# A change to a kernel

A Trainium2 kernel in Tile. Each change is traced through the code before it is run; then its result is given, and at the end why.

## The inputs

From the reference program:

~~~python
D_MODEL = 1024
BATCH = 1
SEQ = 512
DEPTH = 2
N_EVEN = (DEPTH + 1) // 2
N_ODD = DEPTH // 2
EPS = 1e-6
NEG = -1e30
TINY = 1e-30
Q_BLOCK = 128
D_FF = 2816
NUM_BUCKETS = 32
MAX_DISTANCE = 2048
N_BIAS_COLS = 16
MLA_HEADS = 8
MLA_Q_RANK = 256
MLA_KV_RANK = 128
MLA_NOPE = 64
MLA_ROPE = 32
MLA_V = 64
MLA_QK_DIM = MLA_NOPE + MLA_ROPE
ROPE_THETA = 10000.0
DIL_PATTERNS = ((128, 1), (512, 4), (2048, 16))
DIL_HEADS_PER_GROUP = 4
DIL_HEADS = DIL_HEADS_PER_GROUP * len(DIL_PATTERNS)
DIL_HEAD_DIM = 64
DIL_BIAS_COL0 = 0
SWA_HEADS = 8
SWA_KV_HEADS = 2
SWA_HEAD_DIM = 64
SWA_WINDOW = 128
SWA_BIAS_COL0 = 0
NSA_HEADS = 8
NSA_KV_HEADS = 2
NSA_HEAD_DIM = 64
NSA_CMP_LEN = 32
NSA_CMP_STRIDE = 16
NSA_CMP_HIDDEN = 128
NSA_SLC_BLOCK = 64
NSA_TOP_N = 16
NSA_WINDOW = 512
NSA_FORCE = 1e6
NSA_BIAS_COL0 = 8
AB_MLA_COLS = MLA_Q_RANK + MLA_KV_RANK + MLA_ROPE
AB_DIL_COLS = 3 * DIL_HEADS * DIL_HEAD_DIM
AB_IN = AB_MLA_COLS + AB_DIL_COLS
CD_IN = CD_SWA_COLS + CD_NSA_COLS
~~~

The reference program's inputs, by name, type and shape:

~~~text
x: float32 [1, 512, 1024]
rel_bias: float32 [32, 16]
ffn1_norm: float32 [2, 1024]
ffn1_w_gate: float32 [2, 1024, 2816]
ffn1_w_up: float32 [2, 1024, 2816]
ffn1_w_down: float32 [2, 2816, 1024]
mix_norm: float32 [2, 1024]
ffn2_norm: float32 [2, 1024]
ffn2_w_gate: float32 [2, 1024, 2816]
ffn2_w_up: float32 [2, 1024, 2816]
ffn2_w_down: float32 [2, 2816, 1024]
ab_w_in: float32 [1, 1024, 2720]
mla_q_a_norm: float32 [1, 256]
mla_w_q_b: float32 [1, 256, 768]
mla_kv_a_norm: float32 [1, 128]
mla_w_kv_b: float32 [1, 128, 1024]
mla_q_norm: float32 [1, 96]
mla_k_norm: float32 [1, 96]
dil_q_norm: float32 [1, 64]
dil_k_norm: float32 [1, 64]
ab_w_out: float32 [1, 768, 1024]
cd_w_in: float32 [1, 1024, 2072]
swa_q_norm: float32 [1, 64]
swa_k_norm: float32 [1, 64]
swa_sinks: float32 [1, 8]
nsa_q_norm: float32 [1, 64]
nsa_k_norm: float32 [1, 3, 64]
nsa_cmp_pos: float32 [1, 2, 32, 64]
nsa_cmp_w1: float32 [1, 2, 2048, 128]
nsa_cmp_w2: float32 [1, 2, 128, 64]
cd_w_out: float32 [1, 1024, 1024]
~~~

## The kernel

This version passes the check below. Parts that the changes do not touch are left out, as marked.

~~~python
import math
from contextlib import ExitStack
import numpy as np
import concourse.bass as bass
import concourse.tile as tile
from concourse import mybir
F32 = mybir.dt.float32
F32R = mybir.dt.float32r
I32 = mybir.dt.int32
AF = mybir.ActivationFunctionType
OP = mybir.AluOpType
AX = mybir.AxisListType
T = 512
D = 1024
KT = D // 128
FF = 2816
NF = FF // 128
HF = NF // 2
EPS = 1e-6
CONSTS = ("perm", "imask", "cs", "rgain", "lgain", "dgain", "mgain", "sgain", "ngain", "sinks", "cpos", "cw2", "cbig", "cok")
NORMS = 6
NB, NCOL = 32, 16
BIG = 1e30
EDGES = list(range(1, 17)) + [math.ceil(16 * 128 ** (k / 16)) for k in range(1, 16)]
FAMS = {"F0": (256, (0, 4), 1, 0, 128, 1),
        "F1": (128, (4, 8), 4, 0, 127, 1),
        "F2": (128, (8, 12), 4, 0, 124, 4),
        "F3": (256, (0, 8), 1, 0, 127, 1),
        "F4": (512, (8, 16), 1, 0, 511, 1)}
UNITS = {"x": 8, "xm": 16, "z": 26, "o": 8, "qk": 4, "e": 9, "t": 3, "h": 2, "b": 5}
BANKS = {"s": 2, "t": 2, "o": 1, "q": 1, "f": 2}
TERMS = ((0, 0), (1, 0), (0, 1))
ORDER0 = """a10 p0 a00 a01 a11 a20 a03 a21 h0 !a13 p1 s10 a02 !h1 !h2 !h3 h4 !s00 a12 a23 s02 !h5 !s11 a22 !h6
            !s12 s01 h7 !o00 o01 o10 !o11"""
SCALE_F, SCALE_D, SCALE_T, SCALE_W = "vgvg", "gavv", "ggav", "avgv"
SQUARE = "ggva"
PARTS0 = [1, 0], [3, 4, 5, 2]
ORDER1 = """c q0 C n S0 q1 !v D0 s00 u0 !s01 !u1 W0 s02 s03 w00 !S1 !W1 w01 w02 !w03 s10 !D1 s11 !w10 w11 s12
            !s13 w12 w13"""
PARTS1 = [5, 4], [2, 6], [1, 0, 3, 7]
def nat(x, i):
    return x[:, i * 128:(i + 1) * 128]
def res(x, i):
    return x.rearrange("p (s a) -> p a s", a=4)[:, i, :]
class Trunk:
    def __init__(self, ctx, tc, A):
        self.tc, self.nc, self.A = tc, tc.nc, A
        self.pu = ctx.enter_context(tc.tile_pool(name="pu", bufs=1))
        self.pw = ctx.enter_context(tc.tile_pool(name="pw", bufs=1))
        self.pc = ctx.enter_context(tc.tile_pool(name="pc", bufs=1))
        self.sm = ctx.enter_context(tc.tile_pool(name="sm", bufs=1))
        self.pd = ctx.enter_context(tc.tile_pool(name="pd", bufs=1, space=bass.MemoryType.DRAM))
        self.pp = ctx.enter_context(tc.tile_pool(name="pp", bufs=1, space=bass.MemoryType.PSUM))
        nc, c = self.nc, self.pc
        self.on = {"v": nc.vector, "g": nc.gpsimd}
        self.gn = c.tile([128, NORMS, KT], F32, name="gn")
        nc.sync.dma_start(self.gn, A["gains"])
        self.ones = c.tile([128, 128], F32, name="ones")
        nc.vector.memset(self.ones, 1.0)
        self.onesr = c.tile([128, 128], F32R, name="onesr")
        nc.vector.tensor_copy(self.onesr, self.ones)
    def load_consts(self):
        for n in CONSTS:
            t = self.pc.tile(list(self.A[n].shape), F32, name=n)
            setattr(self, n, t)
            self.nc.sync.dma_start(t, self.A[n])
    def consts(self):
        nc, c = self.nc, self.pc
        self.identr = c.tile([128, 128], F32R, name="identr")
        nc.vector.tensor_copy(self.identr, self.ident)
        for t, v in ((self.dgain, -0.125), (self.mgain, -96 ** -0.5)):
            nc.vector.tensor_scalar(t[:, 0:1], t[:, 0:1], t[:, 1:2], v, OP.mult, OP.mult)
        for t, k in ((self.sgain, 1), (self.ngain, 3)):
            for j in range(1, k + 1):
                nc.vector.tensor_scalar(t[:, j:j + 1], t[:, j:j + 1], t[:, 0:1], -0.125, OP.mult, OP.mult)
        nc.vector.tensor_scalar(self.sinks[:, 1], self.sinks[:, 0], -1.0, None, OP.mult)
    def u(self, tag, name, dt=F32):
        return self.pu.tile([128, 512], dt, name=name, tag=tag, bufs=UNITS[tag])
    def ps(self, tag, name, dt=F32):
        return self.pp.tile([128, 512], dt, name=name, tag=tag, bufs=BANKS[tag])
    def small(self, shape, name, bufs=2):
        return self.sm.tile(shape, F32, name=name, tag=name, bufs=bufs)
    def mid(self, shape, name):
        return self.sm.tile(shape, F32, name=name, tag="mid", bufs=4)
    def ahead(self, mark):
        return self.tc.high_priority(offset=self.tc.cur_priority - mark)
    def emit(self, order, steps):
        mark = self.mark = self.tc.cur_priority
        for name in order.split():
            step, *args = steps[name.strip("!")[0]], *map(int, name.strip("!")[1:])
            if name[0] == "!":
                with self.ahead(mark):
                    step(*args)
            else:
                step(*args)
    def load(self, src):
        a, b = src.shape[1:]
        raw = self.pw.tile([128, a * b], F32, name="raw", tag="raw", bufs=3)
        self.nc.sync.dma_start(raw, src.rearrange("p a b -> p (a b)"))
        return raw
    def weight_parts(self, n):
        return (self.pw.tile([128, n], F32R, name="w" + t, tag="w" + t, bufs=2) for t in ("hi", "lo"))
    def weight(self, src):
        a, b = src.shape[1:]
        raw = self.load(src)
        hi, lo = self.weight_parts(a * b)
        with self.tc.high_priority(offset=1000):
            self.split(raw, hi, lo)
        return tuple(t.rearrange("p (a b) -> p a b", a=a) for t in (hi, lo))
    def parts(self, src):
        raw, r = self.load(src), []
        n = src.shape[2]
        for i in range(src.shape[1]):
            h, l = (self.u("e", "wp", F32R)[:, :n] for _ in range(2))
            self.split(raw[:, i * n:i * n + n], h, l)
            r.append((h, l))
        return r
    def weights(self, src, per):
        r = []
        for a0 in range(0, src.shape[1], per):
            a1 = min(a0 + per, src.shape[1])
            h, l = self.weight(src[:, a0:a1])
            r += [(h[:, i], l[:, i]) for i in range(a1 - a0)]
        return r
    def mm3(self, p, terms):
        for n, (w, x) in enumerate(terms):
            self.nc.tensor.matmul(p, lhsT=w, rhs=x, start=n == 0, stop=n == len(terms) - 1)
    def split(self, src, hi, lo, scale=None):
        nc = self.nc
        if scale is None:
            nc.scalar.copy(hi, src)
            nc.vector.tensor_tensor(lo, src, hi.bitcast(F32), OP.subtract)
        else:
            nc.scalar.activation(hi, src, AF.Copy, scale=scale)
            nc.vector.scalar_tensor_tensor(lo, src, scale, hi.bitcast(F32), OP.mult, OP.subtract)
    def norm_tile(self, j, d, spill=False, squares=True):
        nc = self.nc
        x = self.x[d]
        if spill:
            nc.sync.dma_start(self.xd[d], x)
        hi, lo = self.u("xm", "xh", F32R), self.u("xm", "xl", F32R)
        self.split(x, hi, lo, self.gn[:, j, d:d + 1])
        self.xg.append((hi, lo))
        if squares:
            self.squares(d)
    def squares(self, d):
        nc, x = self.nc, self.x[d]
        if d == 0:
            self.sq = self.u("z", "sqa")
            nc.scalar.activation(self.sq, x, AF.Square)
        else:
            t = self.u("z", "sqt")
            nc.scalar.activation(t, x, AF.Square)
            nc.gpsimd.tensor_tensor(self.sq, self.sq, t, OP.add)
    def norm_scale(self, *sels):
        nc = self.nc
        sels = sels or (nat,)
        p, n = self.ps("q", "pss"), 4 * len(sels)
        for k in range(n):
            nc.tensor.matmul(p[:, k:k + 1], lhsT=sels[k // 4](self.sq, k % 4), rhs=self.ones[:, 0:1],
                             start=True, stop=True)
        r = self.small([128, n], "rms%d" % n)
        self.rsq(r, p[:, 0:n], D)
        return r
    def rsq(self, r, ss, n, s=None):
        nc = self.nc
        m = self.small(list(r.shape), "rsm")
        if s is None:
            nc.vector.tensor_scalar(m, ss, 1.0 / n, EPS, OP.mult, OP.add)
            self.rsqrt(r, m)
            return
        by = lambda x: x.rearrange("p (a b) -> p a b", a=4)
        sb = s[:, :, None].to_broadcast([128, 4, r.shape[1] // 4])
        nc.vector.tensor_tensor(by(m), by(ss), sb, OP.mult)
# ... lines 175 to 178 left out
    def rsqrt(self, r, m, t=None):
        nc = self.nc
        t = self.small(list(r.shape), "rst") if t is None else t
        nc.vector.tensor_scalar(r.bitcast(I32), m.bitcast(I32), -0.5, float(0x5F3759DF), OP.mult, OP.add)
        for _ in range(3):
            nc.vector.tensor_tensor(t, r, r, OP.mult)
            nc.vector.scalar_tensor_tensor(t, t, -0.5, m, OP.mult, OP.mult)
            nc.vector.scalar_tensor_tensor(r, t, 1.5, r, OP.add, OP.mult)
    def norm_wide(self):
        nc = self.nc
        h, l = self.u("z", "sqh", F32R), self.u("z", "sql", F32R)
        self.split(self.sq, h, l)
        p = self.ps("q", "pss")
        self.mm3(p, [(self.onesr, h), (self.onesr, l)])
        rb, m, t = (self.u("z", "rb") for _ in range(3))
        nc.vector.tensor_scalar(m, p, 1.0 / D, EPS, OP.mult, OP.add)
        self.rsqrt(rb, m, t)
        return rb
    def norm_narrow(self):
        nc = self.nc
        r = self.norm_scale()
        dg = self.u("z", "dg")
        for i in range(4):
            nc.vector.tensor_scalar(dg[:, i * 128:(i + 1) * 128], self.ident, r[:, i:i + 1], None, OP.mult)
        p = self.ps("q", "prb")
        nc.tensor.matmul(p, lhsT=self.ones, rhs=dg, start=True, stop=True)
        rb = self.u("z", "rb")
        nc.scalar.copy(rb, p)
        return rb
    def ffn(self, li, nj, out=None, setup=None, spill=False, w0=None):
# ... lines 209 to 211 left out
        self.xg = []
        atags = ["o"] * 8 + ["e"] * 9 + ["b"] * 3 + ["qk"] * 2
        for half in range(2):
            a = []
            for f in range(half * HF, (half + 1) * HF):
                w = w0 if f == 0 and w0 else self.weights(gu[f], 4)
                ps = self.ps("s", "pg"), self.ps("t", "pu")
                for n, p in enumerate(ps):
                    self.mm3(p, [(w[k][x][:, n * 128:n * 128 + 128], xg[k][y]) for k in range(KT) for x, y in TERMS])
                    if (f, n) == ((1, 0) if w0 else (0, 1)):
                        rb = self.norm_narrow() if w0 else self.norm_wide()
                    if (f, n) == (1, 0):
                        self.gated(a, first, rb, atags)
# ... lines 225 to 228 left out
                if setup and f > 1:
                    next(setup, None)
            for d in range(KT):
                w = self.weights(dn[half, d], 6)
                p = self.ps("f", "py")
# ... lines 234 to 240 left out
    def gated(self, a, ps, rb, atags):
        nc = self.nc
        tg, tu = self.u("t", "tg"), self.u("t", "tu")
        nc.vector.tensor_tensor(tg, ps[0], rb, OP.mult)
        nc.scalar.activation(tg, tg, AF.Silu)
        nc.vector.tensor_tensor(tu, ps[1], rb, OP.mult)
        nc.vector.tensor_tensor(tu, tu, tg, OP.mult)
        n = 2 * len(a)
        ah, al = self.u(atags[n], "ah", F32R), self.u(atags[n + 1], "al", F32R)
        self.split(tu, ah, al)
        a.append((ah, al))
    def load_x(self):
        nc = self.nc
        self.x, self.xg = [], []
        self.xd = [self.pd.tile([128, T], F32, name="xd%d" % d, tag="xd%d" % d) for d in range(KT)]
        w, starts = [], [0, 1, 2, 4, 6]
        for d in range(KT):
            if d % 4 == 0:
                raw = self.pw.tile([128, 1024], F32, name="raw", tag="raw", bufs=3)
                parts = raw, *self.weight_parts(1024)
            if d in starts:
                n = min(e for e in starts + [KT] if e > d)
                r, h, l = (t[:, d % 4 * 256:((n - 1) % 4 + 1) * 256] for t in parts)
                nc.sync.dma_start(r, self.A["gu"][0][0][:, d:n].rearrange("p a b -> p (a b)"))
# ... lines 265 to 270 left out
        self.ident = self.pc.tile([128, 128], F32, name="ident")
        nc.sync.dma_start(self.ident, self.A["ident"])
        for d in range(KT):
            self.squares(d)
        return w
    def bias_build(self):
        nc = self.nc
        rel = self.pc.tile([NCOL, NB], F32, name="rel")
# ... lines 279 to 286 left out
        for n in range(16, NB):
            lo, hi = EDGES[n - 1], min(EDGES[n], T) if n < NB - 1 else T
            if lo < hi:
                nc.gpsimd.tensor_copy(full[:, T - hi:T - lo], rel[:, NB - 1 - n:NB - n].to_broadcast([NCOL, hi - lo]))
        for t, (c, _, dist, d0, d1, step) in list(zip(v, FAMS.values()))[:-1]:
# ... lines 292 to 296 left out
        for (name, (c, cols, *_)), t in zip(FAMS.items(), v):
            n = cols[1] - cols[0]
            if name == "F4":
                yield
                yield
            dr = self.bias[name] = self.pd.tile([n, 128, c + 127], F32, name="d" + name, tag="d" + name)
            for h in range(0, n, 4):
                hs, w = slice(cols[0] + h, cols[0] + h + 4), t.shape[1]
                nc.scalar.dma_start(dr[h:h + 4, :, :w], t[hs, None, :].to_broadcast([4, 128, w]))
                if w < c + 127:
                    nc.scalar.dma_start(dr[h:h + 4, :, w:], v[1][hs, None, 128:].to_broadcast([4, 128, 127]))
                yield
    def bias_load(self, name, h0, n, dst):
        dr = self.bias[name]
        c = FAMS[name][0]
        m = c + 127
        src = bass.AP(tensor=dr.tensor, offset=dr.offset + h0 * 128 * m + 127,
                      ap=[[m - 1, 128], [128 * m, n], [1, c]])
        with self.tc.high_priority(offset=self.tc.cur_priority - self.mark):
            self.nc.sync.dma_start(dst.rearrange("p (h c) -> p h c", c=c), src)
    def proj(self, src, sel, emit, tags="ff"):
        n = src.shape[2]
        banks = [self.ps(t, "pz") for t in tags]
        if len(banks) == 2:
            ps = [banks[i // 2][:, (i % 2) * 256:(i % 2) * 256 + n] for i in range(4)]
        else:
            ps = [b[:, :n] for b in banks]
        per = 1024 // n
        w = []
        for k0 in range(0, KT, per):
            ks = range(k0, min(k0 + per, KT))
            w += [(ks, self.weight(src[:, ks[0]:ks[-1] + 1]))]
        for ks, wt in w:
            for i in range(4):
                for k in ks:
                    for a, b in TERMS:
                        first = k == 0 and a == b and (i % 2 == 0 or len(banks) == 4)
                        self.nc.tensor.matmul(ps[i], lhsT=sel(self.xg[k][b], i), rhs=wt[a][:, k - ks[0]], start=first,
                                              stop=k == KT - 1 and b == 1, skip_group_check=True)
        for i in range(4):
            emit(i, ps[i])
    def head_norm(self, zs, dst=None, r=None):
        nc = self.nc
        h, w = zs[0].shape[1:]
        s = r
        rf = self.small([128, 4 * h], "hr", 3)
        r = rf.rearrange("p (a b) -> p a b", a=4)
        for i, z in enumerate(zs):
            t = self.u("h", "sq")
            tv = t[:, :h * w].rearrange("p (a b) -> p a b", a=h)
            if SQUARE[i] == "a":
                nc.scalar.activation(tv, z, AF.Square)
            else:
                self.on[SQUARE[i]].tensor_tensor(tv, z, z, OP.mult)
            nc.vector.tensor_reduce(r[:, i], tv, AX.X, OP.add)
        self.rsq(rf, rf, w, s)
        for i, z in enumerate(zs):
            if dst is None:
                nc.vector.tensor_tensor(z, z, r[:, i, :, None].to_broadcast([128, h, w]), OP.mult)
            else:
                nc.vector.tensor_tensor(dst[i], z[:, :, None, :].to_broadcast([128, h, 2, w]),
                                        r[:, i, :, None, None].to_broadcast([128, h, 2, w]), OP.mult)
    def transposes(self, p, blocks):
        for o, s in blocks:
            self.nc.tensor.transpose(p[:o[0], o[1]:o[1] + 128], s,
                                     self.identr if s.dtype == F32R else self.ident)
    def copy(self, dst, src, scale=None):
        nc = self.nc
        if scale is None:
            nc.scalar.copy(dst, src)
        else:
            nc.scalar.activation(dst, src, AF.Copy, scale=scale)
    def scores(self, sp, s, nbias, st, ss, init=3e38):
        nc = self.nc
        nc.vector.tensor_tensor_reduce(s, sp, nbias, 1.0, init, OP.add, OP.min, st)
        nc.scalar.activation(s, s, AF.Exp, bias=st, scale=-1.0, accum_out=ss)
    def qk(self, d, q, terms, start, cols):
        for n, (a, b) in enumerate(terms):
            self.nc.tensor.matmul(d, lhsT=a[:, q * 128:(q + 1) * 128], rhs=b[:, cols[0]:cols[1]],
                                  start=start and n == 0, stop=n == len(terms) - 1, skip_group_check=True)
    def full_scores(self, terms, bias):
# ... lines 378 to 381 left out
        e = [u0[:, 0:128], u0[:, 256:512], u1[:, :384], u2]
        least = 256 if terms[0][0].dtype == F32R else 0
        for i in (3, 2, 0, 1):
            w = max(least, 128 * (i + 1))
            self.qk(dst[i][:, :w], i, terms, i != 1, (0, w))
            for j in ((), (0, 1), (2,), (3,))[i]:
                w = 128 * (j + 1)
                self.scores(dst[j][:, :w], e[j], bias[:, 512 - w:], st[:, j:j + 1], ss[:, j:j + 1])
        return e, ss
    def scale_rows(self, e, w, how):
        nc = self.nc
        if how == "a":
            nc.scalar.activation(e, e, AF.Copy, scale=w)
        else:
            self.on[how].tensor_scalar(e, e, w, 1.0, OP.mult, OP.mult)
    def pt(self, blocks, tag="t"):
        p = self.ps("t", "pt")
        self.transposes(p, [((128, n * 128), v) for n, v in enumerate(blocks)])
        t = self.u(tag, "th")
        n = len(blocks) * 128
        self.copy(t[:, :n], p[:, :n])
        return t
    def pv(self, o, v, t, start, stop):
        self.nc.tensor.matmul(o, lhsT=v, rhs=t, start=start, stop=stop, skip_group_check=True)
    def full_pv(self, o, v, e, rs, first, last):
        for i in range(4):
            self.scale_rows(e[i], rs[:, i:i + 1], SCALE_F[i])
        blk = lambda j, i: e[i][:, j * 128:(j + 1) * 128]
        a = self.pt([blk(0, i) for i in range(4)])
        self.pv(o, v[0], a, first, False)
        b = self.pt([blk(1, i) for i in range(1, 4)])
        self.pv(o[:, 128:], v[1], b[:, 0:384], False, False)
        c = self.pt([blk(2, 2), blk(2, 3), blk(3, 3)])
        self.pv(o[:, 256:], v[2], c[:, 0:256], False, False)
        self.pv(o[:, 384:], v[3], c[:, 256:384], False, last)
    def band_pv(self, o, v, e, last):
        blk = lambda j, i: e[i][:, 128:256] if i == j else e[i][:, 0:128]
        a = self.pt([blk(0, 0), blk(0, 1), blk(1, 1), blk(1, 2)])
        self.pv(o[:, 0:256], v[0], a[:, 0:256], True, False)
        self.pv(o[:, 128:384], v[1], a[:, 256:512], False, False)
        b = self.pt([blk(2, 2), blk(2, 3), blk(3, 3)])
        self.pv(o[:, 256:512], v[2], b[:, 0:256], False, False)
        self.pv(o[:, 384:512], v[3], b[:, 256:384], False, last)
    def band_scores(self, terms, bias, st, ss, init=3e38, tag="e"):
        banks = [self.ps("s", "s0"), self.ps("s", "s1")]
        us = [self.u(tag, "e0"), self.u(tag, "e1")]
        half = lambda x, i: x[i // 2][:, (i % 2) * 256:(i % 2) * 256 + 256]
        e = [half(us, i) for i in range(4)]
        for i in range(4):
            k0 = max(i - 1, 0) * 128
            self.qk(half(banks, i), i, terms, i % 2 == 0, (k0, k0 + 256))
            if i % 2:
                for j in (i - 1, i):
                    d = half(banks, j)
                    if j == 0:
                        self.scores(d[:, 0:128], e[0][:, 128:256], bias[:, 128:256], st[0], ss[0], init)
                    else:
                        self.scores(d, e[j], bias, st[j], ss[j], init)
        return e
    def tile_scores(self, terms, bias, st, ss):
        nc = self.nc
        p, u = self.ps("s", "s0"), self.u("xm", "e0")
        e = [u[:, i * 128:(i + 1) * 128] for i in range(4)]
        for i in range(4):
            self.qk(p[:, i * 128:(i + 1) * 128], i, terms, i == 0, (i * 128, (i + 1) * 128))
        for i in range(4):
            nc.vector.tensor_tensor_reduce(e[i], p[:, i * 128:(i + 1) * 128], bias, 1.0, 3e38, OP.add, OP.min,
                                           st[:, i:i + 1])
        mx = self.small([128, 4], "mx")
        nc.vector.tensor_scalar(mx, st, -1.0, None, OP.mult)
        uv = u.rearrange("p (i k) -> p i k", i=4)
        nc.gpsimd.tensor_tensor(uv, uv, mx[:, :, None].to_broadcast([128, 4, 128]), OP.add)
        nc.scalar.activation(u, u, AF.Exp, scale=-1.0)
        nc.vector.tensor_reduce(ss, uv, AX.X, OP.add)
        return e
    def out_projs(self, name, parts, f, nj):
        for n, ids in enumerate(parts):
            self.out_proj(self.A[name + str(n)], [f[k] for k in ids], nj if n == len(parts) - 1 else None, n == 0)
    def out_proj(self, src, feats, nj, reload=False):
        self.xg = []
        nf = len(feats)
        for d in range(KT):
            w = self.weights(src[d], nf)
            p = self.ps("f", "py")
            self.mm3(p, [(w[f][a], feats[f][b]) for f in range(nf) for a, b in TERMS])
            if reload:
                self.x[d] = self.u("x", "x")
                self.nc.sync.dma_start(self.x[d], self.xd[d])
            self.nc.vector.tensor_tensor(self.x[d], p, self.x[d], OP.add)
            if nj is not None:
                self.norm_tile(nj, d)
    def feature(self, o, tag):
        h, l = self.u(tag, "oh", F32R), self.u(tag, "ol", F32R)
        self.split(o, h, l)
        return h, l
    def mix0(self, nj):
        nc, A = self.nc, self.A
        two = lambda x, i: x[i // 2][:, (i % 2) * 256:(i % 2) * 256 + 256]
        zm = [self.u("z", "zm") for _ in range(4)]
        self.proj(A["abl"], nat, lambda i, p: self.copy(zm[i][:, :416], p), "sstt")
        rr = self.norm_scale(nat, res)
        r = rr[:, 0:4], rr[:, 4:8]
        lat = self.latents(zm, r[0])
        zq, zv, qk = [[None] * 4 for _ in range(3)], [[None] * 2 for _ in range(3)], {}
        def chunk(g, n):
            z, v = zq[g], zv[g]
            if n == 0:
                z[:] = [self.u("z", "zqk") for _ in range(4)]
            if n == 2:
                v[:] = [self.u("z", "zv") for _ in range(2)]
            f = lambda i: two(v, i) if n == 2 else z[i][:, 256 * n:256 * n + 256]
            s = r[g > 0]
            self.proj(A["ab%d" % (3 * g + n)], res if g else nat,
                      lambda i, p: nc.scalar.activation(f(i), p, AF.Copy, scale=s[:, i:i + 1] if n == 2 else 1.0))
            if n == 1:
                self.head_norm([t.rearrange("p (h e) -> p h e", h=8) for t in z], r=s)
        def turned(g):
            for pr in range(2):
                for n in range(2):
                    p, t = self.ps("q", "pt"), self.u("z", "qkt")
                    o = 256 * n + 128 * pr
                    self.transposes(p, [((128, i * 128), zq[g][i][:, o:o + 128]) for i in range(4)])
                    self.copy(t, p, self.dgain[:, 0:1] if n else None)
                    qk[g, pr, n] = t
        preps, f, po = [], {}, {}
        sc = [{}, {}]
        def head(h):
            self.latent_head(lat, preps[h // 4], h % 4, po, "o", f, h // 2)
        self.emit(ORDER0, {
            "a": lambda g, n: chunk(g, n) if n < 3 else turned(g),
            "p": lambda n: preps.append(self.latent_prep(lat, n)),
            "h": head,
            "s": lambda pr, g: self.dil_scores(qk, pr, g, sc[pr]),
            "o": lambda pr, e: self.dil_out(zv, pr, e, sc[pr], f, 4 + pr)})
        self.out_projs("abo", PARTS0, f, nj)
    def dil_scores(self, qk, pr, g, sc):
        if g == 0:
            sc["al"] = self.small([128, 4, 2, 3, 2], "al")
            sc["sp"] = self.small([128, 8, 4], "sp")
        b = self.u("b", "b0")
        self.bias_load("F%d" % g, 2 * pr, 2, b if g == 0 else b[:, 0:256])
        al, sp = sc["al"], sc["sp"]
        q, k = qk[g, pr, 0], qk[g, pr, 1]
        for e in range(2):
            es = slice(64 * e, 64 * e + 64)
            if g == 0:
                sc[g, e] = self.band_scores([(q[es], k[es])], b[:, e * 256:e * 256 + 256],
                                            [al[:, i, 0, 0, e:e + 1] for i in range(4)],
                                            [al[:, i, 1, 0, e:e + 1] for i in range(4)], tag="xm")
            else:
                n = 2 * (g - 1) + e
                sc[g, e] = self.tile_scores([(q[es], k[es])], b[:, e * 128:e * 128 + 128], sp[:, n], sp[:, 4 + n])
    def dil_out(self, zv, pr, e, sc, out, n):
        nc = self.nc
        if e == 0:
            sc["w"] = self.dil_weights(sc["al"], sc["sp"])
            sc["o"] = self.ps("o", "po")
        dd, wp = sc["w"]
        val = lambda g, i: zv[g][i // 2][:, (i % 2) * 256 + pr * 128 + e * 64:
                                         (i % 2) * 256 + pr * 128 + e * 64 + 64]
        oe = sc["o"][64 * e:64 * e + 64]
        for i in range(4):
            x = sc[0, e][i]
            self.scale_rows(x[:, 128:256] if i == 0 else x, dd[:, i, 0, e:e + 1], SCALE_D[i])
        self.band_pv(oe, [val(0, i) for i in range(4)], sc[0, e], False)
        for g in (1, 2):
            for i in range(4):
                self.scale_rows(sc[g, e][i], wp[:, i, (g - 1) * 2 + e:(g - 1) * 2 + e + 1], SCALE_T[i])
            t = self.pt(sc[g, e])
            for i in range(4):
                self.pv(oe.rearrange("p (s a) -> p a s", a=4)[:, i], val(g, i),
                        t[:, i * 128:(i + 1) * 128], False, g == 2 and i == 3)
        if e:
            out[n] = self.feature(sc["o"], "z")
    def dil_weights(self, al, sp):
        nc = self.nc
        mk = self.imask
        spm = self.mid([128, 4, 4, 8], "spm")
        nc.vector.tensor_tensor(spm, sp.rearrange("p n a -> p a n")[:, :, None, :].to_broadcast([128, 4, 4, 8]),
                                mk[:, None, :, None].to_broadcast([128, 4, 4, 8]), OP.mult)
        p = self.ps("q", "pst")
        for a in range(4):
            nc.tensor.matmul(p[:, :32], lhsT=self.perm[:, 0, a], rhs=spm[:, a].rearrange("p i n -> p (i n)"),
                             start=a == 0, stop=a == 3)
        nc.vector.tensor_copy(al[:, :, :, 1:3, :].rearrange("p i t g e -> p i t (g e)"),
                              p[:, :32].rearrange("p (i t n) -> p i t n", i=4, t=2))
        mm = self.small([128, 4, 2], "mm")
        nc.vector.tensor_reduce(mm, al[:, :, 0].rearrange("p i g e -> p i e g"), AX.X, OP.min)
        dd = self.small([128, 4, 3, 2], "dd")
        nc.vector.tensor_tensor(dd, mm[:, :, None, :].to_broadcast([128, 4, 3, 2]), al[:, :, 0], OP.subtract)
# ... lines 572 to 588 left out
    def latents(self, zm, r):
        nc, A = self.nc, self.A
        lat = []
        for n, o in enumerate((0, 128, 256)):
            p = self.ps("s", "plt")
            self.transposes(p, [((128, i * 128), zm[i][:, o:o + 128]) for i in range(4)])
            h, l = self.u("z", "lth", F32R), self.u("z", "ltl", F32R)
            self.split(p, h, l, self.lgain[:, n:n + 1])
            lat.append((h, l))
        ss = self.small([128, 4, 2], "lss", 1)
        zr, ssr = self.small([128, 4, 32], "zr", 1), self.small([128, 4], "lssr", 1)
        for i in range(4):
            for n, v in enumerate((zm[i][:, 0:256], zm[i][:, 256:384])):
                t = self.u("t", "sq")
                nc.vector.scalar_tensor_tensor(t[:, :v.shape[1]], v, (1.0, 2.0)[n], v, OP.mult, OP.mult,
                                               accum_out=ss[:, i, n:n + 1])
            nc.vector.tensor_scalar(zr[:, i], zm[i][:, 384:416], r[:, i:i + 1], None, OP.mult)
        rl = self.small([128, 4, 2], "lr", 1)
        self.rsq(*(x.rearrange("p a b -> p (a b)") for x in (rl, ss)), 256, r)
        t = self.mid([128, 4, 32], "krs")
        nc.vector.tensor_tensor(t, zr, zr, OP.mult)
        nc.vector.tensor_reduce(ssr, t, AX.X, OP.add)
        tab = self.u("z", "tab").rearrange("p (n s i e) -> p n s i e", n=2, s=2, i=4)
        for n in range(2):
            for s in range(2):
                nc.vector.tensor_tensor(tab[:, n, s], self.cs[:, s],
                                        self.rgain[:, n, s, None, :].to_broadcast([128, 4, 32]), OP.mult)
        kr = self.small([128, 4, 32], "kr", 1)
        kt = self.mid([128, 4, 32], "krt")
        nc.vector.tensor_tensor(kr, zr, tab[:, 1, 0], OP.mult)
        nc.vector.tensor_tensor(kt[:, :, 0:16], zr[:, :, 16:32], tab[:, 1, 1, :, 0:16], OP.mult)
        nc.vector.tensor_tensor(kt[:, :, 16:32], zr[:, :, 0:16], tab[:, 1, 1, :, 16:32], OP.mult)
        nc.vector.tensor_tensor(kr, kr, kt, OP.add)
        cmask = self.u("z", "cmask")
        nc.sync.dma_start(cmask, A["cmask"])
        return lat, tab, kr, ssr, rl, cmask
    def latent_prep(self, lt, half):
        nc, A = self.nc, self.A
        lat, tab, kr, ssr, rl, _ = lt
        by = lambda x, a, w: x.rearrange("p (a h e) -> p a h e", a=a, e=w)
        wq, wkv = self.parts(A["qb"][half]), self.parts(A["kvb"][half])
        qn, kn, vv = ([self.u(t, n) for _ in range(2)] for t, n in (("x", "qn"), ("x", "kn"), ("z", "vv")))
        qr, kx = self.u("x", "qr"), self.u("x", "kx")
        qrv, kxv = by(qr, 4, 32), by(kx, 4, 32)
        s8, r8 = self.small([128, 4, 8], "ms"), self.small([128, 4, 8], "mr")
        def squares(src, dst):
            t = self.u("h", "sq")
            nc.scalar.activation(t, src, AF.Square)
            nc.vector.tensor_reduce(dst, t.rearrange("p (a h e) -> p a h e", a=dst.shape[1], h=4), AX.X, OP.add)
        for i in range(4):
            pq, pk = self.ps("s", "pq"), self.ps("t", "pk")
            self.mm3(pq[:, :384], [(nat(lat[k][b], i), wq[k][a]) for k in range(2) for a, b in TERMS])
            self.mm3(pk, [(nat(lat[2][b], i), wkv[0][a]) for a, b in TERMS])
            pqv = pq[:, :384].rearrange("p (h e) -> p h e", h=4)
            hs = slice((i % 2) * 256, (i % 2) * 256 + 256)
            rq, rk = rl[:, i, 0:1], rl[:, i, 1:2]
            nc.scalar.activation(qn[i // 2][:, hs].rearrange("p (h e) -> p h e", h=4), pqv[:, :, :64], AF.Copy, scale=rq)
            nc.vector.tensor_scalar(qrv[:, i], pqv[:, :, 64:], rq, None, OP.mult)
            nc.scalar.activation(kn[i // 2][:, hs], pk[:, :256], AF.Copy, scale=rk)
            nc.vector.tensor_scalar(vv[i // 2][:, hs], pk[:, 256:], rk, None, OP.mult)
            if i % 2:
                squares(qn[i // 2], s8[:, i - 1:i + 1, :4])
                squares(kn[i // 2], s8[:, i - 1:i + 1, 4:])
        m = self.mid([128, 4, 4], "msr")
        squares(qr, m)
        t = self.u("h", "rt")
        tv = by(t, 4, 32)
        bc = lambda s, a, b: tab[:, 0, s, :, None, a:b].to_broadcast([128, 4, 4, b - a])
        nc.gpsimd.tensor_tensor(tv[:, :, :, 0:16], qrv[:, :, :, 16:32], bc(1, 0, 16), OP.mult)
        nc.gpsimd.tensor_tensor(tv[:, :, :, 16:32], qrv[:, :, :, 0:16], bc(1, 16, 32), OP.mult)
        nc.vector.tensor_tensor(qrv, qrv, bc(0, 0, 32), OP.mult)
        nc.vector.tensor_tensor(s8[:, :, :4], s8[:, :, :4], m, OP.add)
        nc.vector.tensor_tensor(s8[:, :, 4:], s8[:, :, 4:], ssr[:, :, None].to_broadcast([128, 4, 4]), OP.add)
        sf, rf = (x.rearrange("p i h -> p (i h)") for x in (s8, r8))
        self.rsq(rf, sf, 96)
        nc.vector.tensor_tensor(qrv, qrv, tv, OP.add)
        nc.vector.tensor_tensor(qrv, qrv, r8[:, :, :4, None].to_broadcast([128, 4, 4, 32]), OP.mult)
        nc.vector.tensor_tensor(kxv, kr[:, :, None, :].to_broadcast([128, 4, 4, 32]),
                                r8[:, :, 4:, None].to_broadcast([128, 4, 4, 32]), OP.mult)
        for o, z in ((0, qn), (4, kn)):
            for n in range(2):
                v = by(z[n], 2, 64)
                self.on["vvgg"[n + o // 2]].tensor_tensor(v, v, r8[:, 2 * n:2 * n + 2, o:o + 4, None].to_broadcast([128, 2, 4, 64]),
                                        OP.mult)
        return (qn, qr), (kn, kx), vv
    def latent_head(self, lt, prep, h, po, tag, out, n):
        nc = self.nc
        cmask = lt[-1]
        e = h % 2
        qk = []
        for j in range(2):
            z, x = prep[j]
            p, t = self.ps("q", "pqt"), self.u("qk", "qt")[:96]
            for i in range(4):
                o, c = (i % 2) * 256 + h * 64, slice(i * 128, (i + 1) * 128)
                nc.tensor.transpose(p[:64, c], z[i // 2][:, o:o + 64], self.ident)
                nc.tensor.matmul(p[64:96, c], lhsT=x[:, i * 128 + h * 32:i * 128 + h * 32 + 32], rhs=self.ident,
                                 start=True, stop=True, skip_group_check=True)
            self.copy(t, p[:96], None if j else self.mgain[:, 0:1])
            qk.append(t)
        vv = prep[2]
        ex, sm = self.full_scores([qk], cmask)
        rs = self.small([128, 4], "rs")
        nc.vector.reciprocal(rs, sm)
        if e == 0:
            po["o"] = self.ps("o", "po")
        self.full_pv(po["o"][64 * e:64 * e + 64],
                     [vv[i // 2][:, (i % 2) * 256 + h * 64:(i % 2) * 256 + h * 64 + 64] for i in range(4)],
                     ex, rs, True, True)
        if e:
            out[n] = self.feature(po["o"], tag)
    def mix1(self, nj):
        nc, A = self.nc, self.A
        gate = self.small([128, 4, 24], "gate", 1)
        two = lambda z: [z[i // 2][:, (i % 2) * 256:(i % 2) * 256 + 256] for i in range(4)]
        def part(n, scaled=False):
            z = two([self.u("z", "zp") for _ in range(2)])
            self.proj(A["cd%d" % n], nat,
                      lambda i, p: nc.scalar.activation(z[i], p, AF.Copy, scale=r[:, i:i + 1] if scaled else 1.0))
            return z
        def heads(z):
            self.head_norm([t.rearrange("p (h e) -> p h e", h=4) for t in z], r=r)
            return z
        zk = two([self.u("z", "zp") for _ in range(2)])
        def emit(i, p):
            nc.scalar.copy(zk[i], p[:, :256])
            nc.vector.tensor_copy(gate[:, i], p[:, 256:280])
        self.proj(A["cd1"], nat, emit, "sstt")
        r = self.norm_scale()
        nk = self.keys(zk, 4, r)
        nc.vector.tensor_tensor(gate, gate, r[:, :, None].to_broadcast([128, 4, 24]), OP.mult)
        nc.scalar.activation(gate, gate, AF.Exp, scale=-1.0)
        nc.vector.tensor_scalar(gate, gate, 1.0, None, OP.add)
        nc.vector.reciprocal(gate, gate)
        gates = gate.rearrange("p i (h b) -> p i h b", b=3)
        zq, zw, wk, wv, nv, zc, f, S = {}, {}, [], [], [], [], {}, {}
        def compress_in():
            zc.extend(self.u("z", "zc") for _ in range(4))
            self.proj(A["cd0"], nat, lambda i, p: nc.scalar.activation(
                zc[i].rearrange("p (h a e) -> p h a e", h=4, a=2),
                p.rearrange("p (h e) -> p h e", h=4)[:, :, None, :].to_broadcast([128, 4, 2, 64]),
                AF.Copy, scale=r[:, i:i + 1]))
        def sel_in(g):
            st = [self.stack(zq[g][i]) for i in range(4)]
            ks = [self.key_t(nk, 2 * b + g, self.ngain[:, 2 + b:3 + b]) for b in range(2)]
            S["n", g] = ks, [self.stack_t(st, h, "qk") for h in range(4)]
        def win_in(g):
            st = [self.stack(zw[g][i]) for i in range(4)]
            k = self.key_t(wk, g, self.sgain[:, 1:2])
            S["w", g] = k, [self.stack_t(st, h, "z") for h in range(4)]
        def kv():
            wv.extend(part(5, True))
            wk.extend(self.keys([z[:, 0:128] for z in wv], 2))
        self.emit(ORDER1, {
            "q": lambda g: zq.update({g: heads(part((2, 6)[g]))}),
            "u": lambda g: zw.update({g: heads(part((4, 7)[g]))}),
            "v": lambda: nv.extend(part(3, True)),
            "n": kv,
            "c": compress_in,
            "C": lambda: S.update({"cmp": self.compress(zc)}),
            "D": lambda g: S.update({("c", g): self.compressed(g, S["n", g][1], gates, S["cmp"])}),
            "S": sel_in,
            "W": win_in,
            "s": lambda g, h: self.selected(g, h, S, nv, gates, S["cmp"] if h % 2 else None, "oz"[g], f, 4 + 2 * g + h // 2),
            "w": lambda g, h: self.window(g, h, S["w", g], wv, S, "oz"[g], f, 2 * g + h // 2)})
        self.out_projs("cdo", PARTS1, f, nj)
    def keys(self, zs, h, r=None):
        kd = [self.u("z", "kd") for _ in range(4)]
        self.head_norm([z.rearrange("p (h e) -> p h e", h=h) for z in zs],
                       [t[:, :h * 128].rearrange("p (h a e) -> p h a e", h=h, a=2) for t in kd], r)
        return kd
    def compress(self, zc):
        nc, A = self.nc, self.A
# ... lines 762 to 832 left out
    def stack(self, z):
        s = self.u("x", "qst", F32R)
        v = s.rearrange("p (h a e) -> p h a e", h=4, a=2)
        self.split(z.rearrange("p (h e) -> p h e", h=4), v[:, :, 0], v[:, :, 1])
        return s
    def stack_t(self, st, h, tag):
        p = self.ps("q", "pqt", F32R)
        self.transposes(p, [((128, i * 128), st[i][:, h * 128:(h + 1) * 128]) for i in range(4)])
        q = self.u(tag, "qst", F32R)
        self.nc.scalar.copy(q, p.bitcast(F32))
        return q
    def key_t(self, kd, n, gain):
        p = self.ps("q", "pkt")
        self.transposes(p, [((128, i * 128), kd[i][:, n * 128:(n + 1) * 128]) for i in range(4)])
        h, l = self.u("z", "kth", F32R), self.u("z", "ktl", F32R)
        self.split(p, h, l, gain)
        return h, l
    def compressed(self, g, qs, gates, cmp):
# ... lines 851 to 853 left out
        t = self.u("z", "sc")
        nc.scalar.copy(t, p)
        p = self.ps("s", "pc")
        self.transposes(p, [((128, i * 128), t[:, i * 128:(i + 1) * 128]) for i in range(4)])
# ... lines 858 to 863 left out
        nc.vector.tensor_tensor(ev, ev, m[:, :, :, None].to_broadcast([128, 4, 4, 32]), OP.subtract)
        nc.scalar.activation(e, e, AF.Exp, scale=-1.0)
        nc.vector.tensor_tensor(ev, ev, self.cok[:, :, None, :].to_broadcast([128, 4, 4, 32]), OP.mult)
        nc.vector.tensor_reduce(m, ev, AX.X, OP.add)
# ... lines 868 to 871 left out
        return self.pt([e[:, i * 128:(i + 1) * 128] for i in range(4)], "z")
    def selected(self, g, h, S, zv, gates, cmp, tag, out, n):
        nc = self.nc
        ks, qs = S["n", g]
# ... lines 876 to 881 left out
        for b in range(2):
            ex, sm = self.full_scores([(qs[h], ks[b][0]), (qs[h], ks[b][1])], nb)
            rs = self.small([128, 4], "rs")
            nc.vector.reciprocal(rs, sm)
            nc.vector.tensor_tensor(rs, rs, gates[:, :, 4 * g + h, 1 + b], OP.mult)
            v = [z[:, b * 128 + g * 64:b * 128 + g * 64 + 64] for z in zv]
            self.full_pv(o, v, ex, rs, b == 0, False)
        if f:
            self.pv(po["o"], cmp[1][g, h // 2], S["c", g], False, True)
            out[n] = self.feature(po["o"], tag)
    def window(self, g, h, ops, zkv, po, tag, out, m):
        nc = self.nc
        k, qs = ops
        f, n = h % 2, 4 * g + h
        if f == 0:
            po["o"] = self.ps("o", "po")
        nb = self.u("b", "b3")[:, 0:256]
        self.bias_load("F3", n, 1, nb)
        s = self.small([128, 3, 4], "ws", 4)
        col = lambda n: [s[:, n, i:i + 1] for i in range(4)]
        ex = self.band_scores([(qs[h], k[0]), (qs[h], k[1])], nb, col(0), col(1), self.sinks[:, 1, n:n + 1])
        nc.scalar.activation(s[:, 2], s[:, 0], AF.Exp, bias=self.sinks[:, 0, n:n + 1], scale=1.0)
        nc.vector.tensor_tensor(s[:, 1], s[:, 1], s[:, 2], OP.add)
        nc.vector.reciprocal(s[:, 1], s[:, 1])
        for i in range(4):
            self.scale_rows(ex[i][:, 128:256] if i == 0 else ex[i], s[:, 1, i:i + 1], SCALE_W[i])
        self.band_pv(po["o"][64 * f:64 * f + 64], [z[:, 128 + g * 64:192 + g * 64] for z in zkv], ex, True)
        if f:
            out[m] = self.feature(po["o"], tag)
def pack_ffn(gate, up, down):
    g = gate.reshape(KT, 128, NF, 128).transpose(2, 1, 0, 3)
    u = up.reshape(KT, 128, NF, 128).transpose(2, 1, 0, 3)
    d = down.reshape(2, HF, 128, KT, 128).transpose(0, 3, 2, 1, 4)
    return np.concatenate([g, u], -1), d
def pack(i):
    A = {}
    A["xT"] = i["x"][0].T.reshape(KT, 128, T).transpose(1, 0, 2)
    gu, dn = [], []
    for l in range(2):
        for n in ("ffn1", "ffn2"):
            g, d = pack_ffn(i[n + "_w_gate"][l], i[n + "_w_up"][l], i[n + "_w_down"][l])
            gu.append(g)
            dn.append(d)
    A["gu"], A["dn"] = np.stack(gu), np.stack(dn)
    gains = [i[n][l] for l in range(2) for n in ("ffn1_norm", "mix_norm", "ffn2_norm")]
    A["gains"] = np.stack(gains).reshape(NORMS, KT, 128).transpose(2, 0, 1)
    A["ident"] = np.eye(128, dtype=np.float32)
    f32 = np.float32
    A["rel"] = i["rel_bias"][::-1].T
    p = np.arange(128)
    A["cmask"] = np.where(384 + p[:, None] - np.arange(512)[None, :] >= 0, 0.0, BIG).astype(f32)
    pm = np.zeros((128, 2, 4, 128), f32)
    for a in range(4):
        pm[:, 0, a] = 4 * (p[:, None] % 32) + a == p[None, :]
        pm[:, 1, a] = pm[:, 0, a].T
    A["perm"] = pm
    A["imask"] = (p[:, None] // 32 == np.arange(4)[None, :]).astype(f32)
    inv = (10000.0 ** (-np.arange(16) / 16)).astype(f32)
    ang = (np.arange(T, dtype=f32)[:, None] * inv[None, :]).astype(np.float64)
    cs = np.stack([np.concatenate([np.cos(ang), np.cos(ang)], 1), np.concatenate([-np.sin(ang), np.sin(ang)], 1)])
    A["cs"] = cs.astype(f32).reshape(2, 4, 128, 32).transpose(2, 0, 1, 3)
    w = i["ab_w_in"][0]
    A["abl"] = w[:, :416].reshape(KT, 128, 416).transpose(1, 0, 2)
    for g in range(3):
        for t in range(3):
            o = 416 + 768 * t + 256 * g
            A["ab%d" % (3 * g + t)] = w[:, o:o + 256].reshape(KT, 128, 256).transpose(1, 0, 2)
    A["qb"] = i["mla_w_q_b"][0].reshape(2, 128, 2, 384).transpose(2, 1, 0, 3)
    kv = i["mla_w_kv_b"][0].reshape(128, 2, 4, 2, 64).transpose(1, 0, 3, 2, 4)
    A["kvb"] = kv.reshape(2, 128, 1, 512)
    A["lgain"] = np.concatenate([i["mla_q_a_norm"][0], i["mla_kv_a_norm"][0]]).reshape(3, 128).T
    qg, kg = i["mla_q_norm"][0], i["mla_k_norm"][0]
    one = np.ones(32, f32)
    A["mgain"] = np.stack([np.concatenate([qg[:64], one]), np.concatenate([kg[:64], one])], 1)
    rg = np.stack([np.stack([v[64:], np.concatenate([v[80:], v[64:80]])]) for v in (qg, kg)])
    A["rgain"] = np.broadcast_to(rg, (128, 2, 2, 32))
    A["dgain"] = np.stack([np.tile(i["dil_q_norm"][0], 2), np.tile(i["dil_k_norm"][0], 2)], 1)
    wo = i["ab_w_out"][0].reshape(6, 128, KT, 128).transpose(2, 1, 0, 3)
    A["abo"] = [wo[:, :, k] for k in PARTS0]
    w = i["cd_w_in"][0]
    o = np.cumsum([0, 512, 128, 128, 512] + [128] * 6 + [24])
    sq, sk, sv, nq, kc, vc, ks, vs, kw, vw, ng = (w[:, o[n]:o[n + 1]] for n in range(11))
    for n, t in enumerate(([kc, vc], [ks, kw, ng], [nq[:, :256]], [vs, vw], [sq[:, :256]], [sk, sv], [nq[:, 256:]],
                           [sq[:, 256:]])):
        t = np.concatenate(t, 1)
        A["cd%d" % n] = t.reshape(KT, 128, t.shape[1]).transpose(1, 0, 2)
    A["sgain"] = np.stack([np.tile(i[n][0], 2) for n in ("swa_q_norm", "swa_k_norm")], 1)
    A["ngain"] = np.stack([np.tile(v, 2) for v in (i["nsa_q_norm"][0], *i["nsa_k_norm"][0])], 1)
    A["sinks"] = np.broadcast_to(np.stack([i["swa_sinks"][0]] * 2), (128, 2, 8))
    A["cpos"] = i["nsa_cmp_pos"][0].reshape(2, 16, 128).transpose(2, 0, 1)
    A["cw1"] = i["nsa_cmp_w1"][0].reshape(2, 16, 128, 128).transpose(0, 2, 1, 3)
    A["cw2"] = i["nsa_cmp_w2"][0].transpose(1, 0, 2)
    tok = np.arange(4)[None, :, None] * 128 + p[:, None, None]
    c = np.arange(32)[None, None, :]
    ok = (c < 31) & (c * 16 + 31 <= tok)
    A["cok"] = ok.astype(f32)
    A["cbig"] = np.where(ok, 0.0, BIG).astype(f32)
    wo = i["cd_w_out"][0].reshape(8, 128, KT, 128).transpose(2, 1, 0, 3)
    A["cdo"] = [wo[:, :, k] for k in PARTS1]
    for n in ("abo", "cdo"):
        A.update({n + str(k): v for k, v in enumerate(A.pop(n))})
    return {k: np.ascontiguousarray(v) for k, v in A.items()}
def build(tc, A, out):
    with ExitStack() as ctx:
        t = Trunk(ctx, tc, A)
        w0 = t.load_x()
        t.ffn(0, 1, setup=t.bias_build(), spill=True, w0=w0)
        t.mix0(2)
        t.ffn(1, 3)
        t.ffn(2, 4, spill=True)
        t.mix1(5)
        t.ffn(3, None, out)
def kernel(**inputs):
    import concourse.bacc as _bacc
    from concourse.bass_utils import run_bass_kernel_spmd as _run
    nc = _bacc.Bacc("TRN2", target_bir_lowering=False, num_devices=1)
    arrays = {"in_" + k: v for k, v in pack({k: np.asarray(v) for k, v in inputs.items()}).items()}
    A = {k[3:]: nc.dram_tensor(k, v.shape, mybir.dt.from_np(v.dtype), kind="ExternalInput").ap()
         for k, v in arrays.items()}
    out = nc.dram_tensor("out_y", (128, KT, T), F32, kind="ExternalOutput").ap()
    with tile.TileContext(nc) as tc:
        build(tc, A, out)
    r = _run(nc, [arrays], core_ids=[0])
    y = r.results[0]["out_y"]
    return np.ascontiguousarray(y.transpose(1, 0, 2).reshape(D, T).T)[None]
~~~

## The check

Each version is built for the chip and then run in the instruction-level simulator with its race detector on. The run must end, and the outputs must be finite and agree with the reference within bounds. A version can fail by a data race, a semaphore race, a deadlock, NaN or inf, wrong values, a read of memory that it has not written, or a refusal by the build. The simulator fills memory that was never written with NaN and refuses most reads of bytes that still belong to an earlier tile. Tile gives a tile its slot at its first write; tiles of one tag take their slots in the order in which the code first writes them, while other ready work may be reordered; a deadlock over slots is found when the kernel is built. The race detector takes semaphore waits and drains, with what follows from them, as order. Queue order serves between TensorE's matmuls and transposes, except in the row-tile case below; on another engine it does not order a compute instruction's write after an earlier compute instruction's read, whatever the distance. It also counts as data races, when nothing orders them, two engines on one PSUM bank and 32-partition quadrant, reads included; two matmuls from different row tiles of one tiling mode into one bank and quadrant; and two Pool instructions in which different Q7 cores both read or both write the same 16 partitions, the cores being counted from each operand's start partition. A wait on an engine's compute instruction covers its earlier compute instructions. Most reads of SBUF or PSUM bytes last written under another tensor's name are refused, padding included.

## Change 1, to the kernel above

~~~diff
--- before.py
+++ after.py
@@ -30,7 +30,7 @@
 UNITS = {"x": 8, "xm": 16, "z": 26, "o": 8, "qk": 4, "e": 9, "t": 3, "h": 2, "b": 5}
 BANKS = {"s": 2, "t": 2, "o": 1, "q": 1, "f": 2}
 TERMS = ((0, 0), (1, 0), (0, 1))
-ORDER0 = """a10 p0 a00 a01 a11 a20 a03 a21 h0 !a13 p1 s10 a02 !h1 !h2 !h3 h4 !s00 a12 a23 s02 !h5 !s11 a22 !h6
+ORDER0 = """a10 p0 a00 a20 a01 h0 !a11 p1 s10 a02 !h1 !h2 !h3 h4 !s00 a12 a21 s02 !h5 !s11 !h6
             !s12 s01 h7 !o00 o01 o10 !o11"""
 SCALE_F, SCALE_D, SCALE_T, SCALE_W = "vgvg", "gavv", "ggav", "avgv"
 SQUARE = "ggva"
@@ -482,19 +482,19 @@
         rr = self.norm_scale(nat, res)
         r = rr[:, 0:4], rr[:, 4:8]
         lat = self.latents(zm, r[0])
-        zq, zv, qk = [[None] * 4 for _ in range(3)], [[None] * 2 for _ in range(3)], {}
-        def chunk(g, n):
-            z, v = zq[g], zv[g]
-            if n == 0:
-                z[:] = [self.u("z", "zqk") for _ in range(4)]
-            if n == 2:
-                v[:] = [self.u("z", "zv") for _ in range(2)]
-            f = lambda i: two(v, i) if n == 2 else z[i][:, 256 * n:256 * n + 256]
-            s = r[g > 0]
-            self.proj(A["ab%d" % (3 * g + n)], res if g else nat,
-                      lambda i, p: nc.scalar.activation(f(i), p, AF.Copy, scale=s[:, i:i + 1] if n == 2 else 1.0))
-            if n == 1:
-                self.head_norm([t.rearrange("p (h e) -> p h e", h=8) for t in z], r=s)
+        zq, zv, qk = {}, {}, {}
+        def queries_keys(g):
+            z = zq[g] = [self.u("z", "zqk") for _ in range(4)]
+            self.proj(A["abqk%d" % g], res if g else nat, lambda i, p: nc.scalar.copy(z[i], p), "ffst")
+            self.head_norm([t.rearrange("p (h e) -> p h e", h=8) for t in z], r=r[g > 0])
+        def values(g):
+            gs = (1, 2) if g else (0,)
+            for k in gs:
+                zv[k] = [self.u("z", "zv") for _ in range(2)]
+            def emit(i, p):
+                for n, k in enumerate(gs):
+                    nc.scalar.activation(two(zv[k], i), p[:, 256 * n:256 * n + 256], AF.Copy, scale=r[g > 0][:, i:i + 1])
+            self.proj(A["abv%d" % g], res if g else nat, emit, "ffst" if g else "ff")
         def turned(g):
             for pr in range(2):
                 for n in range(2):
@@ -508,7 +508,7 @@
         def head(h):
             self.latent_head(lat, preps[h // 4], h % 4, po, "o", f, h // 2)
         self.emit(ORDER0, {
-            "a": lambda g, n: chunk(g, n) if n < 3 else turned(g),
+            "a": lambda g, n: (queries_keys, turned, values)[n](g),
             "p": lambda n: preps.append(self.latent_prep(lat, n)),
             "h": head,
             "s": lambda pr, g: self.dil_scores(qk, pr, g, sc[pr]),
@@ -942,10 +942,11 @@
     A["cs"] = cs.astype(f32).reshape(2, 4, 128, 32).transpose(2, 0, 1, 3)
     w = i["ab_w_in"][0]
     A["abl"] = w[:, :416].reshape(KT, 128, 416).transpose(1, 0, 2)
+    cols = lambda t, g: w[:, 416 + 768 * t + 256 * g:][:, :256]
+    lay = lambda *v: np.concatenate(v, 1).reshape(KT, 128, -1).transpose(1, 0, 2)
     for g in range(3):
-        for t in range(3):
-            o = 416 + 768 * t + 256 * g
-            A["ab%d" % (3 * g + t)] = w[:, o:o + 256].reshape(KT, 128, 256).transpose(1, 0, 2)
+        A["abqk%d" % g] = lay(cols(0, g), cols(1, g))
+    A["abv0"], A["abv1"] = lay(cols(2, 0)), lay(cols(2, 1), cols(2, 2))
     A["qb"] = i["mla_w_q_b"][0].reshape(2, 128, 2, 384).transpose(2, 1, 0, 3)
     kv = i["mla_w_kv_b"][0].reshape(128, 2, 4, 2, 64).transpose(1, 0, 3, 2, 4)
     A["kvb"] = kv.reshape(2, 128, 1, 512)
~~~

### Trace

1. The diff, hunk by hunk.
 - `ORDER0`: `a10/a00/a20` become the q+k projections, `a01/a11/a21` the transposes, and `a02/a12` the values. `a03`, `a13`, `a23` and `a22` are gone. The places of `s10`, `!s00`, `s02` and the heads are kept relative to one another.
 - `chunk` is replaced by `queries_keys(g)` (tag `z`, 4 tiles; PSUM tags `"ffst"`; input `abqk{g}`, 512 columns) and `values(g)` (tag `z`, 2 or 4 tiles; tags `"ff"` for g=0, `"ffst"` for g=1; inputs `abv0` with 256 columns, `abv1` with 512).
 - The step table: `"a"` now dispatches on n to `(queries_keys, turned, values)`.
 - `pack`: `abqk0..2`, `abv0`, `abv1` replace `ab0..ab8`.

2. Host layout. `cols(t, g)` is `w[:, 416+768t+256g:][:, :256]`, the same columns as the removed `o:o + 256`. `abqk{g}` holds q in columns 0:256 and k in 256:512, which matches `o = 256 * n + 128 * pr` in `turned`. `abv1` holds group 1 then group 2, and `emit` reads `256 * n` with `gs = (1, 2)`. The lambdas read `w` when called, before `w` is rebound to `cd_w_in`. The names agree on both sides. No wrong value arises here.

3. Shapes in `proj` for n=512. `per = 1024 // 512 = 2`, so there are four weights of 2×512 = 1024 floats, the same size as `raw`, `whi` and `wlo` already take. Banks are f, f, s, t, one per i, and each output is 512 fp32 = 2 KiB, exactly one bank. `first` is true at k=0, term (0,0) for every i because `len(banks) == 4`, so each bank gets its own clearing matmul. The Trainium skill's PSUM page says that clear covers the whole bank for the quadrants written, and no bank here carries a second group. `stop` falls on k=7, b=1. ScalarE reads PSUM and writes fp32 SBUF, which is legal.

4. Scaling. The removed code copied q and k with scale 1.0 and then called `head_norm(..., r=s)`. The new code copies plainly and calls `head_norm(..., r=r[g > 0])` once, over both halves with h=8. Values still carry `scale=r[g > 0][:, i:i + 1]`. These are the same operations, and every byte of `z[i]` is written before `head_norm` reads it.

5. Do the 26 slots of `z` suffice? After `latents`: 6 latent tiles, `tab`, `cmask` = 8. `a10` gives 12, `p0` 14, `a00` 18, `a20` 22. `a01` writes three `qkt` tiles before the four `zqk` of group 0 die: 25, then 22. `a11` reaches 26 again, then 22. `a11` reaches 25 again, then 22. `a02` gives 19, and with `vv` of `p0` and the `qkt` of group 0 still alive `a12` gives at most 23. `a21` would want 26 at that worst case, but both sets have their last readers (`h3`, `s00`) earlier in the code, so the need falls to 20. The tag is not the trouble by this count.

6. PSUM slots: `s` has 2. Who else takes it, and what does each holder wait for? `band_scores` starts with `banks = [self.ps("s", "s0"), self.ps("s", "s1")]`, so one call occupies both. `s10` calls it through `dil_scores(qk, 1, 0, ...)` with `tag="xm"`, so its outputs `us = [self.u(tag, "e0"), self.u(tag, "e1")]` need `xm` slots.

7. Is any `xm` slot free when `s10` runs? `norm_tile` takes `hi, lo = self.u("xm", "xh", F32R), self.u("xm", "xl", F32R)` for each of 8 values of d: 16 tiles, and `"xm": 16`. They stay in `self.xg`, which every `proj` of `mix0` reads and which is replaced only in `out_proj`. So no `xm` slot returns until the last projection of `mix0` has read `xg`. That was `a22` before; it is `a12` now. In both orders it stands after `s10` and `!s00`.

8. Run `s10`, e=0. i=0: `qk` writes bank `s0`, needing only q, k and a free `s` slot. i=1: `qk` writes the second half, then `scores` for j=0 must first-write `us[0]` in `xm`: no slot. i=2 and i=3: the matmuls fill `s1`, since TensorE work is ready; their scores wait for `us[1]`. Both `s` banks are now held until an `xm` slot comes free.

9. Why did the old code get out? Its remaining projections `a02`, `a12`, `a22` all used the default `tags="ff"`. They needed no `s` bank, finished on f alone, and their last reads of `xg` freed the `xm` slots, so `s10` went on.

10. The new `a12`: `values(1)` calls `proj(A["abv1"], res, emit, "ffst")`. Its third bank, for i=2, is an `s` tile, first written later in the code than the `s` tiles of `s10` and `s00`. It must wait until `s10` releases a bank. `s10` releases one only after its scores have read it, and those need an `xm` slot.

11. Can part of `a12` free an `xm` slot early? The loops are `for ks` / `for i in range(4)` / `for k in ks`. For ks = 0,1 the outputs i=0 and i=1 go to f, then i=2 needs the `s` bank. Every tile `xg[k][b]` is read for all four i, so each of the 16 still has a reader at i=2. `xg[7]` gains nothing either. The cycle is: `s10` scores → `xm` slot → `a12` matmuls at i=2 → `s` bank → `s10` scores.

12. Does the `!` marking open it? `!s00` is raised to the mark and calls the same `band_scores` with `tag="xm"`; if it takes the `s` banks first it blocks in the same manner. Neither `a12` nor `s10` is marked, and between their matmuls priority follows code order, where `s10` leads. `a12` also waits for streamed weights, while `s10` needs only `a01` and a bias load. The f banks do not help, because the tag list is fixed per call.

13. The other `ffst` calls, `a10`, `a00`, `a20`, stand before `s10`; their `s` predecessors are `latents` and `latent_prep`, which ask for no `xm` tile, so they close. `full_scores` is partly left out; its banks do not matter to the cycle, as `s10` alone fills `s`.

14. Races. Slot reuse and bank order are carried by Tile's own dependencies, and no manual wait was removed. No competing fault was found in values or sizes.

15. Weighing. Layout, accumulation flags, scaling and the `z` count close. The remaining finding is a slot cycle between `xm` (16 of 16 held by `xg`) and `s` (2 of 2 held by `s10` or `s00`), made by moving the last projection from f banks to `"ffst"`. It follows from the printed order on every schedule that keeps first writes in code order. The forecast is a deadlock, to be found when the kernel is built.

Verdict before the run: it deadlocks (chance of passing: 5 in 100).

### Result

The version deadlocked.

~~~text
DeadlockException: Deadlock detected!
Tile b0_4681 (needed by I-4682, InstDMACopy from kernel.py::316) is waiting for a slot of tag 'b' of pool 'pu' (bufs=5); all of that tag's slots are held by b0_3794, b0_4240, b0_4438, b0_4545, b0_4649.
Tile pqt_4102 (needed by I-4104, InstMatmult from kernel.py::684) is waiting for a slot of tag 'q' of pool 'pp' (bufs=1); all of that tag's slots are held by pqt_4091.
Tile qt_4092 (needed by I-4101, InstActivation from kernel.py::368) is waiting for a slot of tag 'qk' of pool 'pu' (bufs=4); all of that tag's slots are held by qt_3945, qt_3956, qt_4020, qt_4031.
Tile e0_3798 (needed by I-3802, InstCustomDveAnt from kernel.py::371) is waiting for a slot of tag 'xm' of pool 'pu' (bufs=16); all of that tag's slots are held by xh_2284, xh_2338, xh_2393, xh_2448, xh_2503, xh_2558, xh_2613, xh_2668, xl_2285, xl_2339, xl_2394, xl_2449, xl_2504, xl_2559, xl_2614, xl_2669.
Tile s0_3812 (needed by I-3816, InstMatmult from kernel.py::375) is waiting for a slot of tag 's' of pool 'pp' (bufs=2); all of that tag's slots are held by s0_3796, s1_3797.
Tile whi_4296 (needed by I-4298, InstTensorCopy from kernel.py::131) is waiting for a slot of tag 'whi' (without tag= or offset=, a tile's tag is its name) of pool 'pw' (bufs=2); all of that tag's slots are held by whi_4284, whi_4290.
Tile raw_5072 (needed by I-5073, InstDMACopy from kernel.py::99) is waiting for a slot of tag 'raw' (without tag= or offset=, a tile's tag is its name) of pool 'pw' (bufs=3); all of that tag's slots are held by raw_4294, raw_4300, raw_5056.
Tile kx_3687 (needed by I-3787, InstTensorTensor from kernel.py::666) is waiting for a slot of tag 'x' of pool 'pu' (bufs=8); all of that tag's slots are held by kn_3096, kn_3097, kn_3682, kn_3683, kx_3101, qn_3680, qn_3681, qr_3686.
If the tiles on a line above must be live at the same time, raise bufs= for their tag or give some of them another tag.
  line 1003, in kernel: with tile.TileContext(nc) as tc:
~~~

## Trying a fix

Steps 7 to 11 found it: `e0_3798` waits for `xm`, all held by `xh`/`xl`, while `s0_3796` and `s1_3797` fill `s`. The projection of `a12` therefore stops, holding `whi_4284` and `whi_4290`. Its `s` tile must be first written before `s10`'s, so `a12` moves ahead.

~~~diff
--- before.py
+++ after.py
@@ -31,5 +31,5 @@
 BANKS = {"s": 2, "t": 2, "o": 1, "q": 1, "f": 2}
 TERMS = ((0, 0), (1, 0), (0, 1))
-ORDER0 = """a10 p0 a00 a20 a01 h0 !a11 p1 s10 a02 !h1 !h2 !h3 h4 !s00 a12 a21 s02 !h5 !s11 !h6
+ORDER0 = """a10 p0 a00 a20 a01 h0 !a11 p1 a12 s10 a02 !h1 !h2 !h3 h4 !s00 a21 s02 !h5 !s11 !h6
             !s12 s01 h7 !o00 o01 o10 !o11"""
 SCALE_F, SCALE_D, SCALE_T, SCALE_W = "vgvg", "gavv", "ggav", "avgv"
~~~

`a12` now takes its `s` bank after `p1` and before `s10`; only `a02` then reads `xg` later, on the two `f` banks, so `xm` opens. In `z`, 17 tiles after `p1` become 21 and then 23; `a21` makes at most 26 less what `h3` and `s10` release, which need no later tile. `p1` waits for `x` slots on transposes up to `h3`, using `q` and `qk` only. The left-out banks of `full_scores` remain a moderate risk. Chance of passing: 83 in 100.

The patched version passed the check.

The pass confirms that the cycle is gone: `a12` takes its `s` bank ahead of `s10`. The patch cures the fault and keeps the merged projections, but `s10` can no longer fill its banks before `a12`'s; the patched version was not run on a chip. "Must be first written before `s10`'s" is too strong: banks off `s`, suitably ordered, would also break this cycle. That `whi_4284` and `whi_4290` are `a12`'s is likely only, and the `full_scores` risk rests on left-out lines. "Using `q` and `qk` only" leaves out how `qk` slots come back: the message shows `qt_4092` waiting for one and `p1`'s `kx_3687` waiting for an `x` slot. The four `qk` slots are freed by the heads' scores, which likely need `s` banks behind `s10`'s. `p1` frees its own `s` banks without `kx`, so this closes no cycle with `a12`.

## Why change 1 failed

The rule is the stated slot order: tiles of one tag are first written in the order of the code. Before the change, every projection after `s10`, that is `a02`, `a12` and `a22`, used `"ff"`. So the last reads of `xg` needed no `s` bank, and `s10` could wait for `xm` with both banks full.

On a chip. The build stops while the instructions are being ordered, so no program exists and nothing reaches a chip.

The trace in hindsight. Steps 7 to 11 decided it, and the message shows the same holders.

Step 12's "if it takes the `s` banks first" and step 15's "held by `s10` or `s00`" are false: `s10`'s `s` tiles come first in code order, `!` or not, and the holders that the message names are `s10`'s.

Step 5 took `a12` after `p1` and `a02`; its total of 23 also holds for the patched version, where `a12` comes before `a02`, and no `z` line appears in the message. Step 13 set `full_scores` aside as partly left out; the heads' own wait for `s` stays likely only.

To carry over. When a projection is moved onto other PSUM tags, check whether a step earlier in the code can hold those banks while it waits for slots that only the projection's last reads free. Check the code order of the new tags' other users as well.
